# Score banks of the first memory attention, and removal of the `attend` drivers on the scalar and vector engines

A Trainium2 kernel in raw Bass, reviewed for correctness before it was run.

## The reference

~~~python
import jax, jax.numpy as jnp
from jax import lax
import numpy as np
import math
D_MODEL = 1024
BATCH = 1
SEQ = 512
DEPTH = 2
N_A = DEPTH // 2
N_B = DEPTH - N_A
HEAD_DIM = 64
MEM_LEN = 256
N_MEM_HEADS = 4
MEM_WIDTH = N_MEM_HEADS * HEAD_DIM
MIX_WIDTH = D_MODEL - MEM_WIDTH
CONV_CH = MIX_WIDTH
CONV_WIDTH = 31
N_FOX_HEADS = MIX_WIDTH // HEAD_DIM
D_FF = 2816
FFN_CONV_WIDTH = 3
BLOCK_Q = 128
RMS_EPS = 1e-6
LN_EPS = 1e-5
def rmsnorm(x, g):
    xf = x.astype(jnp.float32)
    y = xf * lax.rsqrt(jnp.mean(xf * xf, axis=-1, keepdims=True) + RMS_EPS)
    return (y * g.astype(jnp.float32)).astype(x.dtype)
def layernorm(x, g, b):
    xf = x.astype(jnp.float32)
    mu = jnp.mean(xf, axis=-1, keepdims=True)
    var = jnp.mean(jnp.square(xf - mu), axis=-1, keepdims=True)
    y = (xf - mu) * lax.rsqrt(var + LN_EPS)
    return (y * g.astype(jnp.float32) + b.astype(jnp.float32)).astype(x.dtype)
def causal_dwconv(x, w, b):
    width, ch = w.shape
    y = lax.conv_general_dilated(
        x, w[:, None, :].astype(x.dtype), window_strides=(1,),
        padding=((width - 1, 0),), dimension_numbers=("NWC", "WIO", "NWC"),
        feature_group_count=ch)
    return y + b
def conformer_conv(u, b_glu, w_dw, b_dw, ln_g, ln_b):
    u = u + b_glu
    a, gate = jnp.split(u, 2, axis=-1)
    v = a * jax.nn.sigmoid(gate)
    v = causal_dwconv(v, w_dw, b_dw)
    v = layernorm(v, ln_g, ln_b)
    return jax.nn.silu(v)
def memory_attention(q, mem_k, mem_v):
    b, s, _ = q.shape
    qh = q.reshape(b, s, N_MEM_HEADS, HEAD_DIM)
    kh = mem_k.reshape(b, -1, N_MEM_HEADS, HEAD_DIM)
    vh = mem_v.reshape(b, -1, N_MEM_HEADS, HEAD_DIM)
    logits = jnp.einsum("bshd,bmhd->bhsm", qh, kh).astype(jnp.float32) * (HEAD_DIM ** -0.5)
    p = jax.nn.softmax(logits, axis=-1).astype(vh.dtype)
    o = jnp.einsum("bhsm,bmhd->bshd", p, vh)
    return o.reshape(b, s, MEM_WIDTH)
def forgetting_attention(q, k, v, cum_logf):
    b, s, h, dh = q.shape
    scale = dh ** -0.5
    outs = []
    for i in range(s // BLOCK_Q):
        q0 = i * BLOCK_Q
        kend = q0 + BLOCK_Q
        qb = q[:, q0:kend]
        kb = k[:, :kend]
        vb = v[:, :kend]
        logits = jnp.einsum("bqhd,bkhd->bhqk", qb, kb).astype(jnp.float32) * scale
        logits = logits + cum_logf[:, :, q0:kend, None] - cum_logf[:, :, None, :kend]
        qpos = q0 + jnp.arange(BLOCK_Q)
        kpos = jnp.arange(kend)
        logits = jnp.where(kpos[None, :] <= qpos[:, None], logits, -jnp.inf)
        p = jax.nn.softmax(logits, axis=-1).astype(vb.dtype)
        outs.append(jnp.einsum("bhqk,bkhd->bqhd", p, vb))
    return jnp.concatenate(outs, axis=1)
def conv_ffn(h, w_up, w_dw, b_dw, w_down):
    u = h @ w_up
    u = causal_dwconv(u, w_dw, b_dw)
    gate, val = jnp.split(u, 2, axis=-1)
    return (jax.nn.silu(gate) * val) @ w_down
def first_inputs(seed: int = 0) -> dict:
    key = jax.random.key(seed)
    ks = jax.random.split(key, 24)
    f32 = jnp.float32
    nrm = lambda k, shape, scale: jax.random.normal(k, shape, f32) * scale
    gain = lambda k, shape: 1.0 + 0.05 * jax.random.normal(k, shape, f32)
    d = D_MODEL
    return {
        "x": jax.random.normal(ks[0], (BATCH, SEQ, d), f32),
        "mem": jax.random.normal(ks[1], (BATCH, MEM_LEN, d), f32),
        "g_mix": gain(ks[2], (DEPTH, d)),
        "w_in_a": nrm(ks[3], (N_A, d, 2 * CONV_CH + MEM_WIDTH), d ** -0.5),
        "b_glu": nrm(ks[4], (N_A, 2 * CONV_CH), 0.02),
        "w_dw_a": nrm(ks[5], (N_A, CONV_WIDTH, CONV_CH), CONV_WIDTH ** -0.5),
        "b_dw_a": nrm(ks[6], (N_A, CONV_CH), 0.02),
        "ln_g": gain(ks[7], (N_A, CONV_CH)),
        "ln_b": nrm(ks[8], (N_A, CONV_CH), 0.02),
        "g_kv": gain(ks[9], (d,)),
        "w_kvf": nrm(ks[10], (d, 2 * MIX_WIDTH + N_FOX_HEADS), d ** -0.5),
        "b_f": 2.0 + 0.5 * jax.random.normal(ks[11], (N_FOX_HEADS,), f32),
        "w_in_b": nrm(ks[12], (N_B, d, MIX_WIDTH + MEM_WIDTH), d ** -0.5),
        "g_mem": gain(ks[13], (d,)),
        "w_mem_kv": nrm(ks[14], (DEPTH, d, 2 * MEM_WIDTH), d ** -0.5),
        "w_out": nrm(ks[15], (DEPTH, d, d), d ** -0.5),
        "g_ffn": gain(ks[16], (DEPTH, d)),
        "w_up": nrm(ks[17], (DEPTH, d, 2 * D_FF), d ** -0.5),
        "w_dw_f": nrm(ks[18], (DEPTH, FFN_CONV_WIDTH, 2 * D_FF), FFN_CONV_WIDTH ** -0.5),
        "b_dw_f": nrm(ks[19], (DEPTH, 2 * D_FF), 0.02),
        "w_down": nrm(ks[20], (DEPTH, D_FF, d), D_FF ** -0.5),
        "g_final": gain(ks[21], (d,)),
    }
def first_block(x, mem, g_mix, w_in_a, b_glu, w_dw_a, b_dw_a, ln_g, ln_b, g_kv, w_kvf, b_f,
              w_in_b, g_mem, w_mem_kv, w_out, g_ffn, w_up, w_dw_f, b_dw_f, w_down, g_final):
    bsz, seq, _ = x.shape
    mem_n = rmsnorm(mem, g_mem)
    k_sh = v_sh = cum_logf = None
    for l in range(DEPTH):
        h = rmsnorm(x, g_mix[l])
        mem_k, mem_v = jnp.split(mem_n @ w_mem_kv[l], 2, axis=-1)
        if l < N_A:
            p = h @ w_in_a[l]
            u, q_mem = p[..., :2 * CONV_CH], p[..., 2 * CONV_CH:]
            mix = conformer_conv(u, b_glu[l], w_dw_a[l], b_dw_a[l], ln_g[l], ln_b[l])
        else:
            if l == N_A:
                hk = rmsnorm(x, g_kv)
                kvf = hk @ w_kvf
                k_sh = kvf[..., :MIX_WIDTH].reshape(bsz, seq, N_FOX_HEADS, HEAD_DIM)
                v_sh = kvf[..., MIX_WIDTH:2 * MIX_WIDTH].reshape(bsz, seq, N_FOX_HEADS, HEAD_DIM)
                f_logit = (kvf[..., 2 * MIX_WIDTH:] + b_f).astype(jnp.float32)
                cum_logf = jnp.cumsum(jax.nn.log_sigmoid(f_logit), axis=1).transpose(0, 2, 1)
            p = h @ w_in_b[l - N_A]
            q, q_mem = p[..., :MIX_WIDTH], p[..., MIX_WIDTH:]
            q = q.reshape(bsz, seq, N_FOX_HEADS, HEAD_DIM)
            mix = forgetting_attention(q, k_sh, v_sh, cum_logf).reshape(bsz, seq, MIX_WIDTH)
        mem_o = memory_attention(q_mem, mem_k, mem_v)
        x = x + jnp.concatenate([mix, mem_o], axis=-1) @ w_out[l]
        x = x + conv_ffn(rmsnorm(x, g_ffn[l]), w_up[l], w_dw_f[l], b_dw_f[l], w_down[l])
    return rmsnorm(x, g_final)
GRID_W = 64
CHUNK = 128
Q_BLOCK = 128
D_A = D_MODEL // 2
H_A = 8
HD_A = D_A // H_A
D_B = D_MODEL // 2
H_B = D_B // HEAD_DIM
KV_HEADS = 2
Q_PER_KV = H_B // KV_HEADS
D_KV = KV_HEADS * HEAD_DIM
ROPE_AXIS_DIM = HEAD_DIM // 2
ROPE_THETA = 10000.0
EPS = 1e-6
SPLITS = (D_A, D_A, D_A, D_B, D_KV, D_KV, D_B)
D_IN = sum(SPLITS)
D_MIX = D_A + D_B
def rmsnorm_2(x, g):
    xf = x.astype(jnp.float32)
    y = xf * lax.rsqrt(jnp.mean(xf * xf, axis=-1, keepdims=True) + EPS)
    return (y * g.astype(jnp.float32)).astype(x.dtype)
def layernorm_2(x, g, b):
    xf = x.astype(jnp.float32)
    mu = jnp.mean(xf, axis=-1, keepdims=True)
    var = jnp.mean(jnp.square(xf - mu), axis=-1, keepdims=True)
    y = (xf - mu) * lax.rsqrt(var + EPS)
    return (y * g.astype(jnp.float32) + b.astype(jnp.float32)).astype(x.dtype)
def axial_rope_tables(seq_len):
    rows = seq_len // GRID_W
    row = jnp.broadcast_to(jnp.arange(rows, dtype=jnp.float32)[:, None], (rows, GRID_W)).reshape(-1)
    col = jnp.broadcast_to(jnp.arange(GRID_W, dtype=jnp.float32)[None, :], (rows, GRID_W)).reshape(-1)
    inv = ROPE_THETA ** (-jnp.arange(0, ROPE_AXIS_DIM, 2, dtype=jnp.float32) / ROPE_AXIS_DIM)
    ang_r = row[:, None] * inv[None, :]
    ang_c = col[:, None] * inv[None, :]
    return jnp.cos(ang_r), jnp.sin(ang_r), jnp.cos(ang_c), jnp.sin(ang_c)
def _rot_half(x, cos, sin):
    n = x.shape[-1] // 2
    c = cos[:, None, :].astype(x.dtype)
    s = sin[:, None, :].astype(x.dtype)
    x1, x2 = x[..., :n], x[..., n:]
    return jnp.concatenate([x1 * c - x2 * s, x2 * c + x1 * s], axis=-1)
def apply_axial_rope(x, tables):
    cr, sr, cc, sc = tables
    xr = _rot_half(x[..., :ROPE_AXIS_DIM], cr, sr)
    xc = _rot_half(x[..., ROPE_AXIS_DIM:], cc, sc)
    return jnp.concatenate([xr, xc], axis=-1)
def gmlp_group(u, v, ln_g, ln_b, ws, sb):
    b, s, _ = v.shape
    nc = s // CHUNK
    vn = layernorm_2(v, ln_g, ln_b).reshape(b, nc, CHUNK, H_A, HD_A)
    z = jnp.einsum('hij,bcjhd->bcihd', ws, vn) + sb.T[None, None, :, :, None]
    return u * z.reshape(b, s, D_A)
def gqa_axial_attention(q, k, v, qn_g, kn_g, tables):
    b, s, _ = q.shape
    q = rmsnorm_2(q.reshape(b, s, H_B, HEAD_DIM), qn_g)
    k = rmsnorm_2(k.reshape(b, s, KV_HEADS, HEAD_DIM), kn_g)
    v = v.reshape(b, s, KV_HEADS, HEAD_DIM)
    q = apply_axial_rope(q, tables)
    k = apply_axial_rope(k, tables)
    scale = HEAD_DIM ** -0.5
    nb = s // Q_BLOCK
    qb = q.reshape(b, nb, Q_BLOCK, KV_HEADS, Q_PER_KV, HEAD_DIM).transpose(1, 0, 2, 3, 4, 5)
    def attend(qblk):
        sc = jnp.einsum('bqkgd,bskd->bkgqs', qblk, k).astype(jnp.float32) * scale
        p = jax.nn.softmax(sc, axis=-1).astype(v.dtype)
        return jnp.einsum('bkgqs,bskd->bqkgd', p, v)
    o = lax.map(attend, qb)
    return o.transpose(1, 0, 2, 3, 4, 5).reshape(b, s, D_B)
def second_inputs(seed: int = 0) -> dict:
    key = jax.random.key(seed)
    ks = jax.random.split(key, 12)
    f32 = jnp.float32
    x = jax.random.normal(ks[0], (BATCH, SEQ, D_MODEL), f32)
    w_in = jax.random.normal(ks[1], (DEPTH, D_MODEL, D_IN), f32) * D_MODEL ** -0.5
    w_out = jax.random.normal(ks[2], (DEPTH, D_MIX, D_MODEL), f32) * D_MIX ** -0.5
    pre_g = 1.0 + 0.05 * jax.random.normal(ks[3], (DEPTH, D_MODEL), f32)
    post_g = 1.0 + 0.05 * jax.random.normal(ks[4], (DEPTH, D_MODEL), f32)
    ln_a_g = 1.0 + 0.05 * jax.random.normal(ks[5], (DEPTH, D_A), f32)
    ln_a_b = 0.02 * jax.random.normal(ks[6], (DEPTH, D_A), f32)
    spatial_w = jax.random.normal(ks[7], (DEPTH, H_A, CHUNK, CHUNK), f32) * CHUNK ** -0.5
    spatial_b = 1.0 + 0.05 * jax.random.normal(ks[8], (DEPTH, H_A, CHUNK), f32)
    q_norm_g = 1.0 + 0.05 * jax.random.normal(ks[9], (DEPTH, HEAD_DIM), f32)
    k_norm_g = 1.0 + 0.05 * jax.random.normal(ks[10], (DEPTH, HEAD_DIM), f32)
    return {"x": x, "w_in": w_in, "w_out": w_out, "pre_g": pre_g, "post_g": post_g,
            "ln_a_g": ln_a_g, "ln_a_b": ln_a_b, "spatial_w": spatial_w, "spatial_b": spatial_b,
            "q_norm_g": q_norm_g, "k_norm_g": k_norm_g}
def second_block(x, w_in, w_out, pre_g, post_g, ln_a_g, ln_a_b, spatial_w, spatial_b, q_norm_g, k_norm_g):
    seq_len = x.shape[1]
    tables = axial_rope_tables(seq_len)
    idx = list(np.cumsum(SPLITS)[:-1])
    for l in range(DEPTH):
        h = rmsnorm_2(x, pre_g[l])
        proj = jnp.einsum('bsd,de->bse', h, w_in[l])
        u_a, v_a, g_a, q, k, v, g_b = jnp.split(proj, idx, axis=-1)
        y_a = gmlp_group(u_a, v_a, ln_a_g[l], ln_a_b[l], spatial_w[l], spatial_b[l]) * jax.nn.silu(g_a)
        y_b = gqa_axial_attention(q, k, v, q_norm_g[l], k_norm_g[l], tables) * jax.nn.silu(g_b)
        y = jnp.concatenate([y_a, y_b], axis=-1)
        out = jnp.einsum('bse,ed->bsd', y, w_out[l])
        x = x + rmsnorm_2(out, post_g[l])
    return x
def setup_inputs(seed=0):
    out = dict(first_inputs(seed))
    for name, value in second_inputs(seed + 1).items():
        if name != "x":
            out[name + "_2"] = value
    return out
def reference(
    x, mem, g_mix, w_in_a, b_glu, w_dw_a, b_dw_a, ln_g, ln_b, g_kv, w_kvf, b_f, w_in_b, g_mem,
    w_mem_kv, w_out, g_ffn, w_up, w_dw_f, b_dw_f, w_down, g_final, w_in_2, w_out_2, pre_g_2,
    post_g_2, ln_a_g_2, ln_a_b_2, spatial_w_2, spatial_b_2, q_norm_g_2, k_norm_g_2,
):
    x = first_block(
        x, mem, g_mix, w_in_a, b_glu, w_dw_a, b_dw_a, ln_g, ln_b, g_kv, w_kvf, b_f, w_in_b,
        g_mem, w_mem_kv, w_out, g_ffn, w_up, w_dw_f, b_dw_f, w_down, g_final,
    )
    return second_block(
        x, w_in_2, w_out_2, pre_g_2, post_g_2, ln_a_g_2, ln_a_b_2, spatial_w_2, spatial_b_2,
        q_norm_g_2, k_norm_g_2,
    )
_drawn_inputs = setup_inputs
def setup_inputs(seed=0):
    import zlib
    import numpy as np
    out = dict(_drawn_inputs(seed))
    spreads = {}
    factors = {'ln_b': 2.724, 'g_mem': 6.029, 'ln_a_b_2': 3.948, 'q_norm_g_2': 8.0, 'k_norm_g_2': 8.0}
    for name, (base, spread) in spreads.items():
        noise = np.random.default_rng([zlib.crc32(name.encode()), seed]).standard_normal(out[name].shape)
        drawn = base * np.exp(spread * noise) if base else spread * noise
        out[name] = __import__('jax').numpy.asarray(drawn.astype(out[name].dtype))
    for name, factor in factors.items():
        out[name] = (out[name] * factor).astype(out[name].dtype)
    return out
~~~

## The kernel before

This version passed the check below.

Parts that the change does not touch are left out, as marked.

~~~python
from contextlib import ExitStack
import concourse.bass as bass
from concourse import mybir
P = 128
T = 512
TM = 256
D = 1024
KT = D // P
HD = 64
MIX = 768
MT = MIX // P
CW = 31
Q = 32
NQ = P // Q
PE_TAPS = (16, 16, 16, 16, 16, 24)
DVE_TAPS = tuple(CW - n for n in PE_TAPS)
ROOT_BITS = float(0x5F3759DF)
ROOT_SCALE = -1.0 / 8192
DFF = 2816
FT = DFF // P
QT = T // P
UNIT = KT * P
SLOTS = 4
LINE = 256
AHEAD = SLOTS - 1
N_FOX = 12
N_MEM = 4
N_GQA = 8
DA = 512
AT = DA // P
CAUSAL = Q * QT * (QT + 1) // 2
RMS_EPS = 1e-6
LN_EPS = 1e-5
EPS_2 = 1e-6
NEG = -1e30
UP_UNITS = 2 * FT
DOWN_PER_TILE = 3
DOWN_UNITS = DOWN_PER_TILE * KT
U_MEM0 = 0
U_QM0 = U_MEM0 + 4
U_GLU = U_QM0 + 2
# ... lines 42 to 45 left out
U_B = U_DN0 + DOWN_UNITS
QM_UNIT, Q_UNIT, F_UNIT = 0, 2, 2 + MT
K_UNIT = (9, 10, 12, 14, 16, 18)
V_UNIT = (11, 13, 15, 17, 19, 20)
B_UNITS = F_UNIT + 1 + 2 * MT
# ... lines 51 to 55 left out
ATT_FIRST = 9
STEP = 6
A_AT = [divmod(16 + 39 * i // 9, KT) for i in range(10)]
B_AT = [(3 + i, 4) for i in range(8)]
B_AT += [divmod(11 * KT + 40 * p // 3 + q, KT) for p in range(MT) for q in (0, 3, 6, 10)]
B_LATE = 7
L2_UNITS = IN2_UNITS + KT
UNITS = U_IN2 + 2 * L2_UNITS
# ... lines 64 to 69 left out
PARAMS = {}
# ... lines 71 to 81 left out
N_PARAMS = _place_params()
FIRST_PARAMS = 2 * KT
N_CONSTS = 3 * P + 2 + N_FOX + Q
HALF_TURN = [(p + 16) % Q for p in range(Q)]
# ... lines 86 to 97 left out
def two_blocks(nc, wstream, xT, memT, params, consts, rope, wsT, sbT, post_rows, out):
    f32, f32r, bf16 = mybir.dt.float32, mybir.dt.float32r, mybir.dt.bfloat16
    i32 = mybir.dt.int32
    ALU = mybir.AluOpType
    ACT = mybir.ActivationFunctionType
    AX = mybir.AxisListType
    MUL, ADD, SUB = ALU.mult, ALU.add, ALU.subtract
    ctx = ExitStack()
    with ctx:
# ... lines 107 to 190 left out
        assert squares_at + KT * (T + TM) * 4 <= take.at()
        qm0 = take("qm0", [P, 2, T])
        mem_kv0 = take("mem_kv0", [P, 4, TM])
        vm0 = take("vm0", [P, 2, TM])
        pt0_at = take.at()
        pt0 = [take(f"pt0_{i}", [P, 2, T]) for i in range(2)]
        part = [put(f"part{i}", [P, T], f32, pt0_at + i * T * 4) for i in range(NQ)]
        prob_m0 = [put("prob_m00", [P, NQ, T], f32, fs_at), put("prob_m01", [P, NQ, T], f32, h0)]
# ... lines 199 to 259 left out
        banks = ctx.enter_context(nc.psum_tensor("banks", [P, 8, T], f32))
# ... lines 261 to 269 left out
        tight = ([two_banks[0], two_banks[2]], bank[6:8], bank[2:4])
        spaced = ([two_banks[1]], bank[4:6], bank[6:7])
        paired = ([two_banks[1], two_banks[2]], (), bank[6:7])
        b_part, b_fold = bank[4:8], bank[3]
        HEAD = (QT - 1) * P
        HEAD_BANKS = 6
        TURNED_LAST = QT - 1 + KT - HEAD_BANKS + 1
        LAST_BANKS = (bank[2], bank[3], bank[5], bank[6], bank[7])
# ... lines 278 to 289 left out
        def sem(name):
            return ctx.enter_context(nc.semaphore(name))
# ... lines 292 to 363 left out
        q_gain = sem("q_gain")
        rope_ok = sem("rope_ok")
        head_scale = sem("head_scale")
        qk_hi = sem("qk_hi")
        qk_lo = sem("qk_lo")
        ga_silu = sem("ga_silu")
        gb_silu = sem("gb_silu")
        tok_up = sem("tok_up")
        tok_down = sem("tok_down")
        z_up = sem("z_up")
        z_down = sem("z_down")
        ya_ok = sem("ya_ok")
        o_down = sem("o_down")
        yb_ok = sem("yb_ok")
        xs_free = sem("xs_free")
        out_done = sem("out_done")
        o_ready = sem("o_ready")
        ss_ok = sem("ss_ok")
        x_ss_ok = sem("x_ss_ok")
        turned = sem("turned")
        post_in = sem("post_in")
        xt_up = sem("xt_up")
        xt_down = sem("xt_down")
        class Attention:
            pass
        attentions = []
        def attention(name, heads, causal, q_of, k_of, v_of, pt, keys, gates, tile0, read, banks=tight):
            a = Attention()
            a.s, a.t, a.o = banks
            a.name, a.heads, a.causal, a.keys, a.gates, a.tile0 = name, heads, causal, keys, gates, tile0
            a.pts = pt
            a.q_of, a.k_of, a.v_of = q_of, k_of, v_of
            a.n = heads // 2 * QT
            a.i0 = sum(b.n for b in attentions)
            a.p0 = sum(b.heads // 2 for b in attentions)
            a.read, a.scale_rows, a.stacked = read, False, False
            attentions.append(a)
            return a
        def pt_of(a, p):
            return a.pts[(a.p0 + p) % len(a.pts)]
        def causal_at(e, qt):
            return CAUSAL * e + Q * (qt * (qt + 1) // 2)
        def mem_at(e, qt):
            return 2 * Q * (QT * e + qt)
        def half(h):
            return slice(HD * (h % 2), HD * (h % 2) + HD)
        def mem_attention(name, qm, kv, vm, pt, read, banks=tight):
            return attention(
                name, N_MEM, False,
                lambda h, qt: qm[half(h), h // 2, qt * P:(qt + 1) * P],
                lambda h, nk: kv[half(h), h // 2, 0:nk],
                lambda h, kt: vm[:, kt, h * HD:(h + 1) * HD], pt, TM, None, MT, read, banks)
        (SP_A, SP_YA, SP_F0, SP_Q, SP_KV, SP_YF, SP_F1, SP_C0, SP_YC0, SP_C1, SP_C1_LAST, SP_YC1) = range(12)
        XF_A, XF_O0, XF_Q, XF_KV, XF_O1, XF_C = range(6)
        att_m0 = mem_attention("m0", qm0, mem_kv0, vm0, [pt0], lambda p: (o_down, p + 1), spaced)
        att_m1 = mem_attention("m1", qm1, mem_kv1, vm1, pt1, lambda p: (o_down, 2 + p + 1), spaced)
        att_f = attention(
            "fox", N_FOX, True,
            lambda h, qt: qf[half(h), h // 2, qt * P:(qt + 1) * P],
            lambda h, nk: kf[half(h), h // 2, 0:nk],
            lambda h, kt: vf[:, kt, h * HD:(h + 1) * HD], pt1, T, gates, 0,
            lambda p: (o_down, 4 + p + 1) if p < MT - 2 else (split_lo, KT * SP_YF + 2 + p + 1), paired)
        att_g = [attention(
            f"gqa{l}", N_GQA, False,
            lambda h, qt: qk[half(h), h // 2, qt * P:(qt + 1) * P],
            lambda h, nk: qk[half(h), 4, 0:nk],
            lambda h, kt: vtok[:, kt, HD * (h % 2):HD * (h % 2) + HD], [], T, None, AT,
            lambda p, l=l: (yb_ok, AT * l + p + 1), paired) for l in range(2)]
        for a in att_g:
            a.scale_rows = True
            a.stacked = True
        def keys_of(a, qt):
            return (qt + 1) * P if a.causal else a.keys
        def steps_in(j):
            first = KT * (j - ATT_FIRST)
            return [(STEP * s - first, s) for s in range(att_g[0].n + 2) if 0 <= STEP * s - first < KT]
        def outputs_before(l):
            return 2 * att_g[0].p0 + 2 * (att_g[0].n // 2) * l
        def batch_turned(s):
            return s // 2 - 2 if s % 2 == 0 and s >= 4 else None
        def batch_weighed(s):
            return s // 2 - 3 if s % 2 == 0 and s >= 6 else None
        def swaps(l, batch):
            return 16 * QT * QT * ((att_g[0].n // 2 * l + batch) // 2 + 1)
        def batches(l, batch):
            return (att_g[0].n // 2) * l + batch + 1
        def b_block(i):
            return (att_m1, i) if i < att_m1.n else (att_f, i - att_m1.n)
        B_BLOCKS = att_m1.n + att_f.n
        def mem_pair(i):
            return {7: 0, 15: 1}.get(i)
        def fox_pair(i, after):
            p, rest = divmod(i - att_m1.n - QT - after, QT)
            return p if rest == 0 and 0 <= p < MT - 2 else None
        FOX_UNITS = [j for j in range(B_UNITS) if j in K_UNIT or j in V_UNIT]
        def a_steps(j, k):
            return [i for i, at in enumerate(A_AT) if at == (j, k)]
        def b_steps(j, k):
            return [i for i, at in enumerate(B_AT) if at == (j, k)]
        M0_TURN = {(6, 2): 0, (8, 5): 1}
        M0_OUT = {(6, 7): 0, (9, 2): 1}
        M0_DOWN = {(7, 1): 0, (9, 4): 1}
        NORMS = [("mem", KT, D, RMS_EPS), ("x", KT, D, RMS_EPS), ("ln", MT, MIX, LN_EPS), ("f0", KT, D, RMS_EPS),
                 ("b", KT, D, RMS_EPS), ("f1", KT, D, RMS_EPS), ("fin", 2 * KT, D, RMS_EPS)]
        for l in range(2):
            NORMS += [(f"pre{l}", 0, D, EPS_2), (f"ln{l}", AT, DA, EPS_2)]
        norm_at = {}
        count = 0
        for n, (name, tiles, _, _) in enumerate(NORMS):
            norm_at[name] = (n, count)
            count += tiles if name not in ("mem", "x", "ln") else 0
        STATS = ["mem", "x", "ln", "f0", "b", "f1", "fin", "pre0", "qk0", "ln0", "pre1", "qk1", "ln1"]
# ... lines 476 to 598 left out
        def _(pool):
# ... lines 600 to 604 left out
            def scale_block(a, i):
# ... lines 606 to 608 left out
                for e in range(2):
# ... lines 610 to 612 left out
                    if a.causal:
                        at = causal_at(e, i % QT)
                        p = prob_f[i // QT % 2][:, :, at:at + nk // NQ]
                    if a in (att_m0, att_m1):
                        at = mem_at(e, i % QT)
                        p = (prob_m0 if a is att_m0 else prob_m)[i // QT][:, :, at:at + nk // NQ]
                    nc.gpsimd.tensor_scalar(p, p, rinv[:, n:n + 1], 1.0, MUL, MUL).then_inc(at_p, 1)
            def scale_probs(a):
# ... lines 621 to 649 left out
            for j in range(2 * MT):
                low((U_GLU + j + AHEAD) % SLOTS, U_GLU + j + AHEAD)
                for k in range(KT):
                    for i in a_steps(j, k):
                        if i < att_m0.n:
                            scale_block(att_m0, i)
                if 6 <= j < 10:
                    diagonals(j - 4)
# ... lines 658 to 662 left out
                        scale_block(*b_block(i))
            lows(U_OUT1 + AHEAD, U_IN2 + ATT_FIRST + AHEAD)
            for l in range(2):
                u0 = U_IN2 + l * L2_UNITS
                for j in range(ATT_FIRST, IN2_UNITS):
                    low((u0 + j + AHEAD) % SLOTS, u0 + j + AHEAD)
                    for _, i in steps_in(j):
                        if i < att_g[l].n:
                            scale_block(att_g[l], i)
                lows(u0 + IN2_UNITS + AHEAD, min(u0 + L2_UNITS + ATT_FIRST + AHEAD, UNITS))
        @block.scalar
        def _(act):
            A = nc.scalar.activation
            own = Tally(act_did, act)
            def high(u, g=0):
                s = u % SLOTS
                if u >= SLOTS:
                    act.wait_ge(unit_used, g * SLOTS + (u - SLOTS + 1))
                act.wait_ge(unit_in[s], g * 16 + (u // SLOTS + 1) * 16)
                A(w_hi[s][:].rearrange("p k c -> p (k c)"), raw[s][:], ACT.Copy).then_inc(unit_hi, 1)
            def high_for(step):
                u = step + AHEAD
                if u < UNITS:
                    high(u)
            def split(no, gain, source, ready=None):
                for k in range(KT):
                    if ready is not None:
                        ready(k)
                    kw = {} if gain is None else {"scale": col(gain, k)}
                    A(xs_hi[:, k, :], source(k), ACT.Copy, **kw).then_inc(split_hi, 1)
            def square(name, k, source, **kw):
                base = norm_at[name][1]
                if base + k >= 2:
                    act.wait_ge(sq_added, base + k - 1)
                dst = sq_va if name in ("ln0", "ln1") else sq
                A(dst[(base + k) % 2][:], source, ACT.Square, **kw).then_inc(squared, 1)
            def tile_free(change, last_unit, k):
                if k < KT - 1:
                    act.wait_ge(xs_free, (KT - 1) * change + k + 1)
                else:
                    act.wait_ge(unit_used, last_unit + 1)
            def residual(first, name, no, gain, change):
                for m in range(KT):
                    if first + m not in (U_OUT0, U_OUT1) and m < KT - 1:
                        high_for(first + m)
                    if m == KT - 1:
                        for k in range(KT - 1):
                            tile_free(change, first + m, k)
                            A(xs_hi[:, k, :], x[:, k, :], ACT.Copy, scale=col(gain, k)).then_inc(split_hi, 1)
                    act.wait_ge(acc_free, accs_before(first + m) + 1)
                    square(name, m, x[:, m, :])
                A(xs_hi[:, KT - 1, :], x[:, KT - 1, :], ACT.Copy, scale=col(gain, KT - 1)).then_inc(split_hi, 1)
                act.wait_ge(split_lo, KT * (no + 1))
                high_for(first + KT - 1)
            def attend(a, hook):
                pairs = a.heads // 2
                for i in range(a.n + 5):
                    if 2 <= i <= a.n + 1:
                        odd_down(a, i - 2)
                    if i < a.n:
                        exponentials(a, i)
                    if i >= 8 and i % QT == 0 and i // QT - 2 < pairs:
                        hook(i // QT - 2)
            def exponentials(a, i):
                nk = keys_of(a, i % QT)
                b = a.i0 + i
                act.wait_ge(at_max, b + 1)
                if a.stacked:
                    l = att_g.index(a)
                    if i % 2 == 0 and batches(l, i // 2) > 2:
                        act.wait_ge(swap_in[i // 2 % 2], swaps(l, i // 2) - 16 * QT * QT)
                    if b >= 2:
                        act.wait_ge(at_inv, b - 1)
                    for e in range(2):
                        n = 2 * (b % 2) + e
                        A(probs_of(i // 2)[:, :, 2 * (i % 2) + e, :],
                          a.s[b % len(a.s)][:, e, :].rearrange("p (c k) -> p c k", k=P), ACT.Exp, bias=nmax[:, n:n + 1],
                          scale=head_r[:, 2 * i + e:2 * i + e + 1], accum_out=rsum[:, n:n + 1]).then_inc(at_exp, 1)
                    return
                if a.causal:
                    p, qt = i // QT, i % QT
                    if qt == 0 and p == 1:
                        act.wait_ge(at_o, 2 * att_m1.p0 + 2)
                    if qt == 0 and p >= 2:
                        act.wait_ge(swap_f_in, 16 * NQ * NQ * (p - 1))
                    act.wait_ge(at_inv, b - 1)
                    for e in range(2):
                        n, at = 2 * (b % 2) + e, causal_at(e, qt)
                        A(prob_f[p % 2][:, :, at:at + nk // NQ].rearrange("p c (t k) -> p t c k", k=Q),
                          a.s[b % len(a.s)][:, e, 0:nk].rearrange("p (t c k) -> p t c k", c=NQ, k=Q), ACT.Exp,
                          bias=nmax[:, n:n + 1], accum_out=rsum[:, n:n + 1]).then_inc(at_exp, 1)
                    return
                if a in (att_m0, att_m1):
                    if b >= 2:
                        act.wait_ge(at_inv, b - 1)
                    for e in range(2):
                        n, at = 2 * (b % 2) + e, mem_at(e, i % QT)
                        A((prob_m0 if a is att_m0 else prob_m)[i // QT][:, :, at:at + nk // NQ].rearrange("p c (t k) -> p t c k", k=Q),
                          a.s[b % len(a.s)][:, e, 0:nk].rearrange("p (t c k) -> p t c k", c=NQ, k=Q), ACT.Exp,
                          bias=nmax[:, n:n + 1], accum_out=rsum[:, n:n + 1]).then_inc(at_exp, 1)
                    return
            def out_high(a):
                def hook(p):
                    act.wait_ge(at_o, 2 * (a.p0 + p) + 2)
                    A(xs_hi[:, a.tile0 + p, :], a.o[(a.p0 + p) % len(a.o)][:], ACT.Copy).then_inc(split_hi, 1)
                return hook
            def values_down(no, dst, src_bank):
                act.wait_ge(vt_up, no + 1)
                A(dst, src_bank, ACT.Copy).then_inc(vt_down, 1)
            def ffn(l, up, dn, name):
                acc0 = accs_before(up)
                pairs0 = l * FT
                w0, b0 = PARAMS[f"w_dw_f{l}"], PARAMS[f"b_dw_f{l}"]
                with act.Fori(0, FT // 2) as g:
                    for j in range(2):
                        u = up + 2 * j
                        for e in range(2):
# ... lines 780 to 833 left out
            def mem_values_down(t):
                act.wait_ge(vt_up, VT_M0 + 2)
                values_down(VT_M0 + t, vm0[:, :, t * P:(t + 1) * P],
                            bank[5][:, t * TM:t * TM + TM].rearrange("p (k c) -> p k c", c=P))
            def parts_down(t):
# ... lines 839 to 846 left out
            for j in range(2 * MT):
# ... lines 848 to 851 left out
                if j == 2:
                    exponentials(att_m0, 0)
                if j >= 2 and j % 2 == 0:
                    gate_sigmoid(j // 2 - 1)
                if 7 <= j < 12:
                    parts_down(j - 7)
                for k in range(KT):
                    for i in a_steps(j, k):
                        if 0 < i < att_m0.n:
                            exponentials(att_m0, i)
            gate_sigmoid(MT - 1)
            high_for(U_MEM1)
            for p in range(2):
                tile_free(XF_A, U_MEM1 - 1, p)
                act.wait_ge(o_down, p + 1)
                A(xs_hi[:, p, :], qm0[:, p, :], ACT.Copy).then_inc(split_hi, 1)
            high_for(U_MEM1 + 1)
            parts_down(MT - 1)
# ... lines 870 to 893 left out
            def y_high(k):
                tile_free(XF_KV, U_B + B_UNITS - 1, k)
                act.wait_ge(o_down, 2 + k + 1)
                src = qm1[:, k, :] if k < 2 else qf[:, k - 2, :]
                A(xs_hi[:, k, :], src, ACT.Copy).then_inc(split_hi, 1)
# ... lines 899 to 902 left out
            for j in range(B_UNITS):
# ... lines 904 to 916 left out
                for k in range(KT):
                    for i in b_steps(j, k):
                        exponentials(*b_block(i))
                    if k == 3 and j - 1 in V_UNIT[:MT - 1]:
                        t = V_UNIT.index(j - 1)
# ... lines 922 to 945 left out
            for l in range(2):
# ... lines 947 to 1008 left out
                for j in range(3, IN2_UNITS):
# ... lines 1010 to 1023 left out
                    for n, (_, i) in enumerate(steps_in(j)):
# ... lines 1025 to 1031 left out
                        if i < a.n:
                            exponentials(a, i)
                    if l == 0 and j == 9:
                        x_turned(7)
# ... lines 1036 to 1105 left out
        def _(dve):
            V = nc.vector
# ... lines 1108 to 1150 left out
                    w = 2 * QT
                if name == "pre1":
                    dve.wait_ge(x_ss_ok, QT)
                else:
                    dve.wait_ge(stat_up, up_no[name] + 1)
                if n:
                    dve.wait_ge(cast_up, cast_no[name])
                m, t = (b_mix[:, TM + 64 * i:TM + 64 * i + w] for i in range(2))
                r = (head_r if name[:2] == "qk" else small)[:, 0:w]
                sums = b_mix[:, 0:w] if name != "pre1" else x_ss[:]
                if name == "ln":
                    channels *= Q
                own.link(V.tensor_scalar(m, sums, 1.0 / channels, eps, MUL, ADD))
                if name == "fin":
                    own.link(V.tensor_scalar(r[:, 0:QT], m[:, 0:QT], EPS_2, None, MUL))
                    own.link(V.scalar_tensor_tensor(out=m[:, QT:w], in0=sums[:, QT:w], scalar=1.0 / channels,
                                                    in1=r[:, 0:QT], op0=MUL, op1=ADD))
                own.link(V.tensor_scalar(t.bitcast(i32), m.bitcast(i32), 1, None, ALU.arith_shift_right))
                own.link(V.tensor_scalar(r.bitcast(i32), t.bitcast(i32), -1.0, ROOT_BITS, MUL, ADD))
                for step in range(3):
                    own.link(V.tensor_tensor(t, m, r, MUL))
                    own.link(V.scalar_tensor_tensor(out=t, in0=t, scalar=-0.5, in1=r, op0=MUL, op1=MUL))
                    ins = V.scalar_tensor_tensor(out=r, in0=t, scalar=1.5, in1=r, op0=ADD, op1=MUL)
                    if step < 2:
                        own.link(ins)
                ins.then_inc(stat_inv, 1)
                if name[:2] == "qk":
                    dve.wait_ge(stat_inv, n + 1)
                    V.tensor_scalar(r[:, 0:8 * QT], r[:, 0:8 * QT], HD ** -0.5, None, MUL).then_inc(head_scale, 1)
            def spread(name, dst, width=T):
                dve.wait_ge(cast_up, cast_no[name] + 1)
                V.tensor_copy(dst[:, 0:width], cast_bank(name)[:, 0:width]).then_inc(cast_down, 1)
                dve.wait_ge(cast_down, cast_no[name] + 1)
            def low(no, gain, k):
                dve.wait_ge(split_hi, KT * no + k + 1)
                V.scalar_tensor_tensor(out=xs_lo[:, k, :], in0=x[:, k, :], scalar=col(gain, k),
                                       in1=xs_hi[:, k, :].bitcast(f32), op0=MUL, op1=SUB).then_inc(split_lo, 1)
            def residual(first, name, no, gain):
                for m in range(KT):
                    u = first + m
                    if m == KT - 1:
                        for k in range(3):
                            low(no, gain, k)
                    src = take_acc(u, accs_before(u))
                    if u in (U_OUT0, U_OUT0 + 1):
                        src = bank[2 + m]
                    if u in (U_OUT1 + 1, U_OUT1 + 2):
                        src = bank[4 + U_OUT1 - u]
                    V.tensor_tensor(x[:, m, :], x[:, m, :], src[:], ADD).then_inc(acc_free, 1)
                    if m == KT - 1:
                        low(no, gain, 3)
                    add_square(name, m)
                for k in range(4, KT):
                    low(no, gain, k)
            def attend(a, hook):
                pairs = a.heads // 2
                for i in range(a.n + 5):
                    if i < a.n:
                        maxima(a, i)
                    if 1 <= i <= a.n:
                        inverses(a, i - 1)
                    if 2 <= i <= a.n + 1:
                        even_down(a, i - 2)
                    if i >= 8 and i % QT == 0 and i // QT - 2 < pairs:
                        hook(i // QT - 2)
            def maxima(a, i):
                nk = keys_of(a, i % QT)
                b = a.i0 + i
                n = 2 * (b % 2)
                dve.wait_ge(at_s, 2 * (b + 1))
                if b >= 2:
                    dve.wait_ge(at_exp, 2 * (b - 1))
                scores_of = a.s[b % len(a.s)][:, :, 0:nk]
                if a.scale_rows:
                    own.link(V.tensor_reduce(nraw[:], scores_of, AX.X, ALU.max, negate=True))
                    V.tensor_scalar(nmax[:, n:n + 1], nraw[:, 0:1], head_r[:, 2 * i:2 * i + 1], None, MUL)
                    V.tensor_scalar(nmax[:, n + 1:n + 2], nraw[:, 1:2], head_r[:, 2 * i + 1:2 * i + 2], None,
                                    MUL).then_inc(at_max, 1)
                else:
                    if a.causal:
                        diagonal = a.s[b % len(a.s)][:, :, nk - P:nk]
                        own.link(V.tensor_tensor(diagonal, diagonal, mask.unsqueeze(1).to_broadcast([P, 2, P]), ADD))
                    V.tensor_reduce(nmax[:, n:n + 2], scores_of, AX.X, ALU.max, negate=True).then_inc(at_max, 1)
            def inverses(a, i):
                b = a.i0 + i
                n = 2 * (b % 2)
                dve.wait_ge(at_exp, 2 * (b + 1))
                if b >= 2:
                    dve.wait_ge(at_p, 2 * (b - 1))
                V.reciprocal(rinv[:, n:n + 2], rsum[:, n:n + 2]).then_inc(at_inv, 1)
            def out_low(a, no):
                def hook(p):
                    k = a.tile0 + p
                    nth = p if no == SP_YA else k
                    dve.wait_ge(split_hi, KT * no + nth + 1)
                    V.tensor_tensor(xs_lo[:, k, :], a.o[(a.p0 + p) % len(a.o)][:], xs_hi[:, k, :].bitcast(f32),
                                    SUB).then_inc(split_lo, 1)
                return hook
            def ffn(l, up, dn, name):
                acc0 = accs_before(up)
                pairs0 = l * FT
                w0 = PARAMS[f"w_dw_f{l}"]
                own.link(V.memset(u_g[:, 0:2], 0.0))
                V.memset(u_v[:, 0:2], 0.0).then_inc(h_lo, 1)
                dve.wait_ge(h_lo, pairs0 + l + 1)
                def pair_down(g, j, banks):
                    pair = g * 2 + j
                    n = g * 2 + (pairs0 + j)
                    for e, dst in enumerate((u_g, u_v)):
                        dve.wait_ge(unit_used, g * 4 + (up + 2 * j + e + 1))
                        V.tensor_tensor(dst[:, 2:T + 2], banks[e], rstd[:], MUL).then_inc(acc_free, 1)
                    for e, (src, dst) in enumerate(((u_g, t_g), (u_v, t_v))):
                        ch = pair + e * FT
                        dve.wait_ge(tap0, n * 2 + (e + 1))
                        V.scalar_tensor_tensor(out=dst[:], in0=src[:, 1:1 + T],
                                               scalar=par[:, bass.ds(ch * 3 + (w0 + 1), 1)], in1=dst[:],
                                               op0=MUL, op1=ADD).then_inc(tap_mid, 1)
                        dve.wait_ge(tap_mid, n * 2 + (e + 1))
                        V.scalar_tensor_tensor(out=dst[:], in0=src[:, 0:T],
# ... lines 1270 to 1328 left out
            for j in range(4):
                mem_down(mem_kv0, j, U_MEM0, bank[4 + j // 2])
            invert("x")
            spread("x", rstd)
            for j in range(2):
                scaled(qm0[:, j, :], U_QM0 + j, factor=HD ** -0.5, bank=bank[2 + j])
            dve.wait_ge(params_in, 16)
            V.tensor_tensor(g_in[:], par[:, PARAMS["g_final"]:PARAMS["g_final"] + KT],
# ... lines 1337 to 1363 left out
            def mem_out_down(p):
                dve.wait_ge(at_o, 2 * p + 2)
                V.tensor_copy(qm0[:, p, :], bank[2][:]).then_inc(o_down, 1)
            def mem_turned(p):
                dve.wait_ge(swap_m0_in, 16 * NQ * NQ * (p + 1))
                V.transpose(prob_m0[p][:].rearrange("p a n -> p (a n)"),
                            swap_m0[p][:].rearrange("p a n -> p (a n)")).then_inc(turned_m0, 1)
            for j in range(2 * MT):
                t = j // 2 - 1
                ahead = a_steps(j, 0) + a_steps(j, 1) if j in (2, 4) else []
                for i in ahead:
                    maxima(att_m0, i)
                    if i == 0:
                        inverses(att_m0, 0)
                        maxima(att_m0, 1)
                if j >= 2 and j % 2 == 0:
                    own.wait()
                    glu_product(t)
                for k in range(KT):
                    at = KT * (j % 2) + k
                    for i in a_steps(j, k):
                        if 1 < i < att_m0.n and i not in ahead:
                            maxima(att_m0, i)
                        if 1 < i < att_m0.n:
                            inverses(att_m0, i)
                    if (j, k) in M0_TURN:
                        mem_turned(M0_TURN[j, k])
# ... lines 1391 to 1394 left out
                    if (j, k) == (2, 2):
                        inverses(att_m0, 1)
                if 8 <= j < 12:
                    conv_finish(j - 8)
# ... lines 1399 to 1407 left out
            for p in range(2):
                dve.wait_ge(split_hi, KT * SP_YA + p + 1)
                V.tensor_tensor(xs_lo[:, p, :], qm0[:, p, :], xs_hi[:, p, :].bitcast(f32), SUB).then_inc(split_lo, 1)
            for j in range(4):
                mem_down(mem_kv1, j, U_MEM1, acc[j // 2])
# ... lines 1413 to 1442 left out
            def out_down(a, p):
                dve.wait_ge(at_o, 2 * (a.p0 + p) + 2)
                dst = qm1[:, p, :] if a is att_m1 else qf[:, p, :]
                V.tensor_copy(dst, a.o[0][:]).then_inc(o_down, 1)
            def turned_mem(p):
                dve.wait_ge(swap_m_in, 16 * NQ * NQ * (p + 1))
# ... lines 1449 to 1476 left out
            for j in range(B_UNITS):
                if j == F_UNIT + 2:
                    gate_logs()
                for k in range(KT):
                    for i in b_steps(j, k):
                        maxima(*b_block(i))
                        if j == F_UNIT + 2:
                            gate_sums()
# ... lines 1485 to 1488 left out
                        if j in FOX_UNITS and k >= KT - 2:
                            unit_down(j)
                        inverses(*b_block(i))
                        if fox_pair(i, QT) is not None:
                            turned_fox(fox_pair(i, QT), 1)
# ... lines 1494 to 1524 left out
            for l in range(2):
# ... lines 1526 to 1602 left out
                for j in range(IN2_UNITS):
# ... lines 1604 to 1611 left out
                    for n, (_, i) in enumerate(steps_in(j)):
                        if j == 18 and n == 1:
                            mixed(0)
                        if i < a.n:
                            maxima(a, i)
                        if j == 19:
                            mixed(2)
# ... lines 1619 to 1623 left out
                        if i < a.n:
                            inverses(a, i)
                        if j == 9 and n == 0:
                            va_sum(1)
# ... lines 1628 to 1726 left out
        def _(pe):
            MM = nc.tensor.matmul
            def products(dst, slot, k, hi, lo, start, stop):
                MM(dst, w_hi[slot][:, k, :], hi, start=start, stop=False)
                MM(dst, w_hi[slot][:, k, :], lo, start=False, stop=False)
                return MM(dst, w_lo[slot][:, k, :], hi, start=False, stop=stop)
            def unit(u, a, hi=xs_hi, lo=xs_lo, width=T, first=None, hook=None, g=0, first_sem=None, lead=0,
                     before=(), freed=None, wait_acc=True,
                     dst=None):
# ... lines 1736 to 1739 left out
                for k in range(KT):
# ... lines 1741 to 1746 left out
                    if freed is not None and k < KT - 1:
                        last.then_inc(freed, 1)
                    if hook is not None and k in hook:
                        hook[k]()
                last.then_inc(unit_used, 1)
            def two_units(u, a, first, before=()):
# ... lines 1753 to 1838 left out
            def enter_first(u, a):
                unit(u, a, first=KT * SP_C0, hook={KT - 1: lambda: stat("fin")})
                unit(u + 1, a + 1, hook={KT - 1: lambda: cast("fin", at=QT)})
                unit(u + 2, a + 2, hook={3: lambda: cast("pre0")}, wait_acc=False, dst=b_s[2])
            def stat(name, src=sq_sum, tiles=QT):
                if name in ("mem", "x"):
# ... lines 1845 to 1899 left out
            def ffn(l, up, dn, name, no):
                a0 = accs_before(up)
                unit(up, a0, first=KT * no, hook={KT - 1: lambda: stat(name)})
                unit(up + 1, a0 + 1, hook={KT - 1: lambda: cast(name)})
                unit(up + 2, a0 + 2, wait_acc=False, dst=bank[4])
                unit(up + 3, a0 + 3, wait_acc=False, dst=bank[5])
# ... lines 1906 to 1968 left out
            def a_step(i):
                if i < att_m0.n:
                    if i == 0:
                        pe.wait_ge(acc_free, U_GLU)
                    scores(att_m0, i)
            def a_output(p):
                pe.wait_ge(turned_m0, p + 1)
                pe.wait_ge(vt_down, VT_M0 + 2)
                pe.wait_ge(at_exp, 2 * att_m0.n)
                if p:
                    pe.wait_ge(o_down, p)
                for k in range(2):
                    for e in range(2):
                        pt = prob_m0[p][:].rearrange("p a (e q t k) -> p e t q a k", e=2, t=2, k=Q)[:, e, k]
                        last = MM(bank[2][half(e), :], att_m0.v_of(2 * p + e, k), pt, start=k == 0, stop=k == 1)
                        if k == 1:
                            last.then_inc(at_o, 1)
# ... lines 1986 to 2015 left out
            def mem_values_up(t):
                pe.wait_ge(acc_free, U_QM0)
                values_up(VT_M0 + t, mem_kv0[:, 2 + t, :], 2)
            def first_stat(name, *where):
                pe.wait_ge(consts_in, 16)
# ... lines 2021 to 2088 left out
            def mem_output(p):
                pe.wait_ge(turned_m, p + 1)
                pe.wait_ge(vt_down, VT_M1 + 2)
                pe.wait_ge(*(att_m1.read(p - 1) if p else att_m0.read(1)))
                for k in range(2):
                    for e in range(2):
# ... lines 2095 to 2119 left out
            for j in range(B_UNITS):
# ... lines 2121 to 2123 left out
                unit(U_B + j, accs_before(U_B) + j,
                     first=KT * SP_Q if j == 0 else KT * SP_KV if j == F_UNIT else None,
                     hook={3: lambda: stat("b")} if j == 0 else {3: lambda: cast("b")} if j == 1 else None,
                     before=before, freed=xs_free if j in (F_UNIT - 1, B_UNITS - 1) else None)
                if j in (2, 3):
# ... lines 2129 to 2158 left out
            for l in range(2):
# ... lines 2160 to 2175 left out
                HEADS_AT = {
# ... lines 2177 to 2289 left out
def _stream(a):
# ... lines 2291 to 2293 left out
    f = np.tile(np.concatenate([kvf[:, 2 * MIX:], np.zeros((D, P // 4 - N_FOX), kvf.dtype)], 1), 4)
# ... lines 2295 to 2309 left out
    for l in range(2):
# ... lines 2311 to 2313 left out
        w = a["w_out_2"][l]
        heads = w[DA:][order]
        w = np.concatenate([heads[:DA - P], w[:DA], heads[DA - P:]])
        parts.append(w.reshape(KT // 2, 2, P, 2, T).transpose(3, 0, 2, 1, 4).reshape(KT, P, UNIT))
    return np.concatenate(parts)
def _params(a):
# ... lines 2320 to 2328 left out
    for l in range(2):
# ... lines 2330 to 2337 left out
        put(f"qn{l}", np.tile(a["q_norm_g_2"][l], 2))
        put(f"kn{l}", np.tile(a["k_norm_g_2"][l], 2))
# ... lines 2340 to 2347 left out
    put("b_f", np.tile(np.concatenate([a["b_f"], np.zeros(P // 4 - N_FOX, np.float32)]), 4))
    return cols
def _consts():
# ... lines 2351 to 2360 left out
    c[:, 3 * P + 2 + N_FOX:] = np.tile(np.eye(Q), (NQ, 1))
# ... lines 2362 to 2370 left out
def kernel(**inputs):
# ... lines 2372 to 2388 left out
    aps = {k: nc.dram_tensor(k, v.shape, mybir.dt.from_np(v.dtype), kind="ExternalInput").ap()
           for k, v in arrays.items()}
    out = nc.dram_tensor("out", (P, QT, 2, T), mybir.dt.float32, kind="ExternalOutput").ap()
# ... lines 2392 to 2395 left out
~~~

## The change

The first memory attention, `att_m0`, moves from the `spaced` bank set to `paired`. Its score blocks then alternate between two bank pairs, so the tensor engine can write block i+1 while block i is still being reduced and exponentiated. Probabilities already go through SBUF swaps, so the `t` banks that `spaced` reserved are no longer needed. The two `attend` functions, superseded by the step tables, are removed.

~~~diff
--- before.py
+++ after.py
@@ -414,9 +414,9 @@
                 lambda h, nk: kv[half(h), h // 2, 0:nk],
                 lambda h, kt: vm[:, kt, h * HD:(h + 1) * HD], pt, TM, None, MT, read, banks)
         (SP_A, SP_YA, SP_F0, SP_Q, SP_KV, SP_YF, SP_F1, SP_C0, SP_YC0, SP_C1, SP_C1_LAST, SP_YC1) = range(12)
         XF_A, XF_O0, XF_Q, XF_KV, XF_O1, XF_C = range(6)
-        att_m0 = mem_attention("m0", qm0, mem_kv0, vm0, [pt0], lambda p: (o_down, p + 1), spaced)
+        att_m0 = mem_attention("m0", qm0, mem_kv0, vm0, [pt0], lambda p: (o_down, p + 1), paired)
         att_m1 = mem_attention("m1", qm1, mem_kv1, vm1, pt1, lambda p: (o_down, 2 + p + 1), spaced)
         att_f = attention(
             "fox", N_FOX, True,
             lambda h, qt: qf[half(h), h // 2, qt * P:(qt + 1) * P],
@@ -713,17 +713,8 @@
                     square(name, m, x[:, m, :])
                 A(xs_hi[:, KT - 1, :], x[:, KT - 1, :], ACT.Copy, scale=col(gain, KT - 1)).then_inc(split_hi, 1)
                 act.wait_ge(split_lo, KT * (no + 1))
                 high_for(first + KT - 1)
-            def attend(a, hook):
-                pairs = a.heads // 2
-                for i in range(a.n + 5):
-                    if 2 <= i <= a.n + 1:
-                        odd_down(a, i - 2)
-                    if i < a.n:
-                        exponentials(a, i)
-                    if i >= 8 and i % QT == 0 and i // QT - 2 < pairs:
-                        hook(i // QT - 2)
             def exponentials(a, i):
                 nk = keys_of(a, i % QT)
                 b = a.i0 + i
                 act.wait_ge(at_max, b + 1)
@@ -1201,19 +1192,8 @@
                         low(no, gain, 3)
                     add_square(name, m)
                 for k in range(4, KT):
                     low(no, gain, k)
-            def attend(a, hook):
-                pairs = a.heads // 2
-                for i in range(a.n + 5):
-                    if i < a.n:
-                        maxima(a, i)
-                    if 1 <= i <= a.n:
-                        inverses(a, i - 1)
-                    if 2 <= i <= a.n + 1:
-                        even_down(a, i - 2)
-                    if i >= 8 and i % QT == 0 and i // QT - 2 < pairs:
-                        hook(i // QT - 2)
             def maxima(a, i):
                 nk = keys_of(a, i % QT)
                 b = a.i0 + i
                 n = 2 * (b % 2)
~~~

## The check

The check is the build for the chip, then a run in the instruction-level simulator with its race detector on. The run must end, and the outputs must be finite and agree with the reference within bounds. The ways it can end:

A. it passes
B. a data race: two accesses to the same memory (SBUF, PSUM or DRAM) that nothing orders, a PSUM bank conflict among them
C. a semaphore race: a wait that different increments can meet, or an increment or clear that is not ordered with a wait and can change what the wait sees
D. deadlock or hang: instructions wait on each other for ever, whether the build finds the cycle, the simulator stops, or the run times out
E. NaN or inf turns up in an output or on the way
F. wrong values: finite, but they differ from the reference by more than the check allows
G. a read of memory that was never written or still holds another tile's data, or an access out of bounds
H. the build refuses the kernel: no space, an operand or instruction that the hardware rules do not allow, or a check of the builder such as low-precision accumulation
I. the chip stops the program with an error

## The review, before the run

**What moves.** `tight` fixes the numbering: `two_banks[k]` is banks 2k and 2k+1. With `spaced`, every m0 score block lands in banks 2-3. With `paired`, `a.s[b % len(a.s)]` and `a.i0 = 0` put even blocks in banks 2-3 and odd blocks (1, 3, 5, 7) in banks 4-5. `a.o` stays `bank[6:7]`, and `a_output` names `bank[2]` directly.

**Score reuse.** `scores` is not shown. If its wait scales with `len(a.s)`, as fox on `paired` suggests, block b waits for the exponentials of b-2. Those follow `at_max` of b-2, so both readers are covered.
- `nmax`, `rsum` and `rinv` are keyed by `b % 2`. Their waits (`at_exp`, `at_inv`, `at_p`) do not depend on the bank set. Safe.
- `at_s`, `at_max` and `at_exp` counts per block do not change. The change only loosens waits, so a new deadlock is unlikely.

**Earlier users of banks 4-5.** `mem_down(mem_kv0, j, U_MEM0, bank[4 + j // 2])` drains the memory units there. `pe.wait_ge(acc_free, U_GLU)` before block 0 covers all six units. Safe.

**Value transposes in bank 5.** This is the place that deserves the least trust.
- `mem_values_up` transposes the m0 values after `acc_free >= U_QM0`. ACT copies them out of `bank[5][:, t * TM:t * TM + TM]`. Two halves of 256 columns fill the bank.
- The only visible PE wait on that copy is `pe.wait_ge(vt_down, VT_M0 + 2)` in `a_output`, first placed at (6,7). `a_step` waits only on `acc_free`, and only for i == 0.
- `A_AT` starts (2,0), (2,4), (3,0). At j == 2 the vector engine runs `maxima(0)`, `inverses(0)`, `maxima(1)` and then `glu_product(0)`. With two accumulators, PE must issue score block 1 before GLU unit 2 can take one, it seems.
- With one buffer, block 1 had to wait for `exponentials(att_m0, 0)`, at the top of ACT's j == 2. Any value copy earlier in ACT's stream was then ordered by accident, and block 1 did not touch bank 5 anyway.
- With two buffers, block 1 is the first user of its pair, so no wait on `at_exp` is expected. Weight halves come from ACT three units ahead, so GLU units 0 and 1 do not prove that ACT reached a copy inside its GLU loop. `mem_values_down` is defined just before that loop.
- Block 1 can therefore write bank 5 while ACT's copy is unordered against it. If the transposes come later instead, they collide with odd score blocks.
- The Trainium skill's PSUM page says a tensor-engine write and a scalar-engine read of one bank and quadrant must be kept apart by a semaphore.

**Later user of banks 4-5.** `b_part = bank[4:8]` appears to hold convolution partials, and `parts_down(0)` runs at j == 7. Block 7 occupies banks 4-5 until its exponential, at (5,6). `inverses(att_m0, 7)` waits `at_exp >= 16` before the vector engine reaches `glu_product(2)` at j == 6. A convolution after a wait for `glu_product(2)` is therefore ordered. One issued before that wait may not be. Less likely, but open.

**Next attention.** m1 still uses banks 2-3 with one buffer, so its first block should wait for block 7. Safe.

**Removed code.** The remaining paths call `maxima`, `exponentials` and `inverses` through step tables. No visible line calls `attend`. `paired` has an empty `t`, and fox and GQA already run with it. A build error would need a hidden `att_m0.t` or `attend` use.

**Numerics and layout.** Exp writes the same `prob_m0` slices from the same view of a `[P, 2, T]` pair. Nothing changes, and no new unwritten read appears.

Chances: A 0.29, B 0.60, C 0.01, D 0.03, E 0.01, F 0.03, G 0.01, H 0.02, I 0.00.
Forecast: B.

## The result

The version failed with a data race.

~~~text
PsumBankConflict: PSUM bank conflict (core 0): PE WRITE(banks) and the earlier Activation READ(banks) both use PSUM bank 5, partitions 0-31, and nothing orders them: the earlier instruction is Activation instruction #46 and engine PE is only synchronized with Activation instructions through #42. Two engines may not access one 2048-byte PSUM bank within the same 32-partition quadrant at the same time, reads included and whether or not their bytes overlap (here partitions 0-127 on Activation and 0-127 on PE): the bank is one single-ported RAM per partition and the hardware does not arbitrate. On trn2 the NEFF runs to completion and NRT reports TRAINIUM_NC_ERROR_TYPE_PSUM_COLLISION (NRT_EXEC_COMPLETED_WITH_ERR, code 1004), a colliding read can return corrupted data and a colliding Activation or DVE write is mostly dropped; measured for every pairing of a PE write, an Activation read or write and a DVE read or write in one block, clean across quadrants and across banks. Order the two with a semaphore wait, or put them on different banks. (neuron-cc's scheduler fences such pairs, in a pass concourse does not run; Tile serializes the accesses to each PSUM bank.)
Prior Instruction I-1447 : ACT Activation wait:S[vt_up]>=2 out=[dt.float32@vm0_105_set+128:[[512, 128], [256, 2], [1, 128]]] in=[dt.float32@banks_set+2816:[[4096, 128], [1, 256]], 0, 1, 0] func=ActivationFunctionType.Copy  update:S[vt_down]++1
Current Instruction I-6151 :  PE Matmult out=[dt.float32@banks_set+2560:[[4096, 128], [1, 256]]] in=[dt.float32@mem_kv0_104_set+65536:[[1024, 64], [1, 256]], dt.float32@qm0_103_set+65664:[[1024, 64], [1, 128]]] start_tensor_calc=True stop_tensor_calc=True tile_size=(64, 128) tile_position=(64, 0)  update:S[at_s]++1
~~~

## The repair

A later version passed the same check. Against the failing version:

~~~diff
--- before.py
+++ after.py
@@ -1944,18 +1944,20 @@
                 for k in range(KT):
                     last = MM(dst, w_lo[u % SLOTS][:, k, :], mem_hi[:, k, :], start=False, stop=k == KT - 1)
                 last.then_inc(unit_used, 1)
             def half_bank(b, j):
                 return b[:, j % 2 * TM:j % 2 * TM + TM]
             def a_step(i):
                 if i < att_m0.n:
                     if i == 0:
                         pe.wait_ge(acc_free, U_GLU)
+                    if i == 1:
+                        pe.wait_ge(vt_down, VT_M0 + 2)
                     scores(att_m0, i)
             def a_output(p):
                 pe.wait_ge(turned_m0, p + 1)
                 pe.wait_ge(vt_down, VT_M0 + 2)
                 pe.wait_ge(at_exp, 2 * att_m0.n)
                 if p:
                     pe.wait_ge(o_down, p)
                 for k in range(2):
                     for e in range(2):
~~~

## Why

**The two accesses.** The message can be decoded against the code.
- `banks` holds 8 × 512 fp32 columns per partition.
- The scalar engine reads at offset 2816 = 5 · 512 + 256, which is the second half of bank 5. It writes `vm0` at +128 and increments `vt_down`. That is `mem_values_down` with t = 1, copying `bank[5][:, t * TM:t * TM + TM]` out to `vm0`.
- The tensor engine writes at offset 2560 = 5 · 512, the first half of bank 5, and increments `at_s`. Its query operand starts at 65664 = 64 · 1024 + 128, so partition 64, `h // 2` = 0, qt = 1. Its keys start at partition 64 of `mem_kv0`. This is head 1 of score block 1 of `att_m0`.

**The cause.** The line `att_m0 = mem_attention("m0", ..., paired)` brings it in. Under `spaced` all score blocks went to `two_banks[1]`, banks 2-3, and never met bank 5. Under `paired`, `a.s[b % len(a.s)]` with b = 1 picks `two_banks[2]`, banks 4-5. The value transposes of the same attention still pass through bank 5.

**What fails to order them.**
- `a_step` waits only on `acc_free`, and only for `i == 0`. The copy increments `vt_down`.
- The visible tensor-engine wait for this copy is `pe.wait_ge(vt_down, VT_M0 + 2)` in `a_output`. That function also waits for all 2 · `att_m0.n` exponentials, so it comes after block 1.
- Block 1 is the first score block in its pair, so reuse of the score buffer gives no earlier exponential to wait for. The body of `scores` is left out, but the message confirms that nothing it does helps: PE is synchronized through Activation #42, and the copy is #46.

**Bytes.** The reported pair shares no bytes: columns 256-511 are read and columns 0-255 are written. `nk` is `TM` = 256, so head 1 fills only the first half of the bank. The conflict is over the bank. The t = 0 copy does read columns 0-255, which block 1 overwrites. Its call and its instruction number are not shown, so the evidence does not settle whether it too was unordered.

**The repair.** The lines `if i == 1:` and `pe.wait_ge(vt_down, VT_M0 + 2)` remove the fault.
- The wait in the message, `vt_up>=2` for t = 1, puts `VT_M0` at 0, so the new wait asks for 2. Both copies increment `vt_down` in one engine's order, so 2 means both have been read out.
- Block 1 is the first odd block. Blocks 3, 5 and 7 follow it on the tensor engine and need no wait of their own for these copies.
- This is a real ordering of reader before writer, for both halves of the bank, so it cures the fault rather than silencing the check.
- The same wait in `a_output` is now redundant for m0, and harmless.

The removal of the two `attend` functions has nothing to do with it: the repaired version keeps them removed and passes. In that pass the check also found no fault with the later user of these banks that the review left open, `b_part`, which the repair did not change.

The evidence does not settle which wait carries PE to #42, nor where in the scalar engine's stream `mem_values_down` is called.

## On a chip

Yes, if the two accesses overlap in time. The Trainium skill's PSUM page says a tensor-engine write and a scalar-engine read in one bank and quadrant raise a collision error (status 1004) even at disjoint columns, and that the colliding read mostly returns wrong data, here the values in `vm0`. Whether they would overlap in a given run on the chip is not shown.

## The review in hindsight

The review was right, and named the very pair reported. The deciding step was to list the other users of banks 4-5 once odd blocks moved there, and to find that the only visible wait on the value copy sits in `a_output` while "`a_step` waits only on `acc_free`, and only for i == 0". The remark that block 1 "is the first user of its pair, so no wait on `at_exp` is expected" explained why double buffering gave no cover.

One step does not hold. "With two accumulators, PE must issue score block 1 before GLU unit 2 can take one" is wrong: block 1, placed at (2,4), is issued inside GLU unit 2, and the argument did not need the step.

The review also did not work out which bytes meet. With `nk` = 256, head 1 covers columns 0-255 only, so it shares bytes with the t = 0 copy and only the bank with the t = 1 copy. The `b_part` doubt it left open turned out to be no fault.

## What to carry to other kernels

When a tile is given a second PSUM buffer, list every other user of the new banks over the same stretch of code, and find for each the wait that puts it before the first write there or after the last access there. The first block in a new buffer has no earlier block to wait for, so buffer-reuse waits do not protect it against older users. Compare by bank and 32-partition quadrant, not by columns: disjoint halves of one bank still conflict. A wait that stands at the consumer of a copied-out result does not protect the bank it was copied from, if another writer comes earlier.
